# A change to a kernel

A Trainium2 kernel in Tile. Each change is traced through the code before it is run; then its result is given, and at the end why.

## The inputs

From the reference program:

~~~python
D_MODEL = 2048
BATCH = 1
SEQ = 256
DEPTH = 2
HEAD_DIM = 128
N_GROUPS = 4
HEADS_PER_GROUP = D_MODEL // (N_GROUPS * HEAD_DIM)
GROUP_WIDTH = HEADS_PER_GROUP * HEAD_DIM
DIFF_QK_DIM = HEAD_DIM // 2
Q_BLOCK = 128
MOBA_BLOCK = 256
MOBA_TOPK = 3
MOBA_Q_CHUNK = 32
ROPE_THETA = 10000.0
NORM_EPS = 1e-6
DIFF_SUBLN_EPS = 1e-5
FFN_HIDDEN = -(-8 * D_MODEL // (3 * 256)) * 256
SPLIT_SIZES = (GROUP_WIDTH, GROUP_WIDTH, GROUP_WIDTH, HEADS_PER_GROUP,
               GROUP_WIDTH, GROUP_WIDTH, GROUP_WIDTH,
               GROUP_WIDTH, GROUP_WIDTH, GROUP_WIDTH,
               GROUP_WIDTH, GROUP_WIDTH, GROUP_WIDTH)
IN_COLS = sum(SPLIT_SIZES)
kernel_name = 'hybrid_parallel_heads_fox_moba_diff_stickbreak'
_drawn_inputs = setup_inputs
def setup_inputs(seed: int = 0) -> dict:
    key = jax.random.key(seed)
    ks = jax.random.split(key, 16)
    f32 = jnp.float32
    def nrm(k, shape, scale):
        return jax.random.normal(k, shape, f32) * scale
    return {
        'x': nrm(ks[0], (BATCH, SEQ, D_MODEL), 1.0),
        'w_in': nrm(ks[1], (DEPTH, D_MODEL, IN_COLS), D_MODEL ** -0.5),
        'b_fgate': nrm(ks[2], (DEPTH, HEADS_PER_GROUP), 0.1),
        'w_out': nrm(ks[3], (DEPTH, D_MODEL, D_MODEL), D_MODEL ** -0.5),
        'diff_lq1': nrm(ks[4], (DEPTH, DIFF_QK_DIM), 0.1),
        'diff_lk1': nrm(ks[5], (DEPTH, DIFF_QK_DIM), 0.1),
        'diff_lq2': nrm(ks[6], (DEPTH, DIFF_QK_DIM), 0.1),
        'diff_lk2': nrm(ks[7], (DEPTH, DIFF_QK_DIM), 0.1),
        'diff_subln': 1.0 + nrm(ks[8], (DEPTH, HEAD_DIM), 0.02),
        'attn_norm': 1.0 + nrm(ks[9], (DEPTH, D_MODEL), 0.02),
        'w_gate': nrm(ks[10], (DEPTH, D_MODEL, FFN_HIDDEN), D_MODEL ** -0.5),
        'w_up': nrm(ks[11], (DEPTH, D_MODEL, FFN_HIDDEN), D_MODEL ** -0.5),
        'w_down': nrm(ks[12], (DEPTH, FFN_HIDDEN, D_MODEL), FFN_HIDDEN ** -0.5),
        'ffn_norm': 1.0 + nrm(ks[13], (DEPTH, D_MODEL), 0.02),
        'final_norm': 1.0 + nrm(ks[14], (D_MODEL,), 0.02),
    }
def setup_inputs(seed=0):
    import zlib
    import numpy as np
    out = dict(_drawn_inputs(seed))
    spreads = {}
    factors = {'b_fgate': 4.133, 'diff_subln': 5.739, 'ffn_norm': 3.142, 'final_norm': 2.795}
    for name, (base, spread) in spreads.items():
        noise = np.random.default_rng([zlib.crc32(name.encode()), seed]).standard_normal(out[name].shape)
        drawn = base * np.exp(spread * noise) if base else spread * noise
        out[name] = jnp.asarray(drawn.astype(out[name].dtype))
    for name, factor in factors.items():
        out[name] = (out[name] * factor).astype(out[name].dtype)
    return out
~~~

## The kernel

This version passes the check below.

~~~python
import math
from collections import deque
from contextlib import ExitStack
import numpy as np
import concourse.bass as bass
import concourse.tile as tile
from concourse import mybir
from concourse._compat import with_exitstack
F32 = mybir.dt.float32
F32R = mybir.dt.float32r
BF16 = mybir.dt.bfloat16
AF = mybir.ActivationFunctionType
ALU = mybir.AluOpType
AX = mybir.AxisListType.X
PSUM = bass.MemoryType.PSUM
P = 128
D = 2048
S = 256
DEPTH = 2
WARM = 9
NH = 4
HD = 128
GW = NH * HD
NJ = D // P
FFN = 5632
NF = FFN // P
GC = 512
NFC = FFN // GC
EPS = 1e-6
SUB_EPS = 1e-5
NEG = -3.0e38
ORDER = ("diff", "moba", "sb", "fox")
COL0 = {"fox": 0, "moba": 3 * GW + NH, "diff": 6 * GW + NH, "sb": 9 * GW + NH}
FG0 = 3 * GW
STATIONARY = {"fox": "q", "moba": "q", "diff": "q", "sb": "k"}
HEAD0 = {"fox": 0, "moba": 4, "diff": 8, "sb": 12}
def turned(n):
    return np.arange(n).reshape(n // GC, 4, 4, 32).transpose(0, 2, 1, 3).reshape(-1)
def columns(name, which):
    c0 = COL0[name] + "qkv".index(which) * GW
    order = np.arange(GW)
    if which != "v":
        order = order.reshape(NH, 4, 32).transpose(1, 0, 2).reshape(-1)
    return c0 + order
TABLES = {"moba": (0, 256), "diff": (1024, 128)}
C_ID = 1536
C_ONE = C_ID + P
C_U = C_ONE + P
C_SL = C_U + P
C_KEEP = C_SL + P
C_TRI = C_KEEP
C_NU = C_TRI + P
C_NONE = C_NU + P
C_MQ = C_NONE + P
C_MK = C_MQ + P
C_ALL = C_MK + P
def constants():
    c = np.zeros((P, C_ALL), np.float32)
    pos = np.arange(S, dtype=np.float32)
    for name, dim in (("moba", HD), ("diff", HD // 2)):
        inv = (1.0 / (np.float32(10000.0) ** (np.arange(0, dim, 2, dtype=np.float32) / np.float32(dim)))).astype(np.float32)
        ang = (pos[:, None] * inv[None, :]).astype(np.float32)
        at, n = TABLES[name]
        for m, f in enumerate((np.cos, np.sin)):
            tab = np.tile(f(ang).reshape(2, P, -1, 1, 32), (1, 1, 1, NH, 1)).reshape(2, P, n)
            c[:, at + 2 * n * m:at + 2 * n * m + 2 * n] = tab.transpose(1, 0, 2).reshape(P, 2 * n)
    i = np.arange(P)[:, None]
    j = np.arange(P)[None, :]
    for at, m in ((C_ID, i == j), (C_ONE, i == i + 0 * j), (C_U, i > j), (C_TRI, i <= j), (C_SL, i < j)):
        c[:, at:at + P] = m
    c[:, C_NU:C_NU + P] = -1.0 * (i >= j)
    c[:, C_NONE:C_NONE + P] = -1.0
    c[:, C_MQ:C_MQ + P] = np.where(j > i, NEG, 0.0)
    c[:, C_MK:C_MK + P] = np.where(j <= i, NEG, 0.0)
    return c
V_GA, V_GF, V_WF, V_SUB, V_B, V_LAM = 0, 16, 32, 96, 97, 104
V_LAYER = V_LAM + 4 * 64
V_ALL = DEPTH * V_LAYER
def lay_out(inp):
    pd, pf = turned(D), turned(FFN)
    x_t = np.ascontiguousarray(inp["x"][0].T[pd].reshape(NJ, P, S).transpose(1, 0, 2))
    vec = np.zeros((P, V_ALL), np.float32)
    blocks = np.empty((sum(n for _, _, n in plan()), P, 1024), np.float32)
    at = 0
    def put(w, rows, cols, wide):
        nonlocal at
        m = w[rows][:, cols] if not isinstance(cols, slice) else w[rows, cols]
        k = 1024 // wide
        nb = m.shape[0] // (k * P)
        blocks[at:at + nb] = m.reshape(nb, k, P, wide).transpose(0, 2, 1, 3).reshape(nb, P, 1024)
        at += nb
    for l in range(DEPTH):
        w_in, every = inp["w_in"][l][pd], slice(None)
        v = vec[:, l * V_LAYER:(l + 1) * V_LAYER]
        v[:, V_GA:V_GA + 16] = inp["attn_norm"][l][pd].reshape(16, P).T
        v[:, V_GF:V_GF + 16] = inp["ffn_norm"][l][pd].reshape(16, P).T
        v[:, V_WF:V_WF + 64] = w_in[:, FG0:FG0 + NH].reshape(16, P, NH).transpose(1, 0, 2).reshape(P, 64)
        v[:, V_SUB] = inp["diff_subln"][l]
        v[:, V_B:V_B + NH] = inp["b_fgate"][l]
        for n, name in enumerate(("diff_lq1", "diff_lk1", "diff_lq2", "diff_lk2")):
            v[:, V_LAM + 64 * n:V_LAM + 64 * (n + 1)] = inp[name][l]
        for kind, what, nb in plan():
            if what[0] != l:
                continue
            if kind == "in":
                put(w_in, every, columns(*what[1:]), GC)
            elif kind == "out":
                order = np.concatenate([HEAD0[g] * P + np.arange(GW) for g in ORDER])
                put(inp["w_out"][l], order[what[2] * 256:what[2] * 256 + 256], np.arange(what[1] * GC, what[1] * GC + GC), GC)
            elif kind == "ffn":
                c = slice(what[1] * GC, what[1] * GC + GC)
                for n, name in enumerate(("w_gate", "w_up")):
                    blocks[at:at + NJ, :, n * GC:n * GC + GC] = inp[name][l][:, c][pd].reshape(NJ, P, GC)
                at += NJ
            else:
                put(inp["w_down"][l], pf, slice(what[1] * GC, what[1] * GC + GC), GC)
    fin = np.ascontiguousarray(np.broadcast_to(inp["final_norm"], (P, D)))
    return {"x_t": x_t, "vec": vec, "w": blocks, "consts": constants(), "fin": fin}
OUT_ORDER = [(c, kb) for c in range(2) for kb in range(6)] + [(c, kb) for c in range(2) for kb in range(6, 8)]
OUT_ORDER += [(c, kb) for c in range(2, 4) for kb in range(8)]
def plan():
    out = []
    for l in range(DEPTH):
        for g in ORDER:
            out += [("in", (l, g, which), 8) for which in ("vqk" if g == ORDER[0] else "qkv")]
        out += [("out", (l, c, kb), 1) for c, kb in OUT_ORDER]
        out += [("ffn", (l, c), NJ) for c in range(NFC)]
        out += [("down", (l, c), NFC * 2) for c in range(4)]
    return out
@with_exitstack
def trunk(ctx: ExitStack, tc: tile.TileContext, x_t, vec, w, consts, fin, y):
    nc = tc.nc
    V, A, G, T = nc.vector, nc.scalar, nc.gpsimd, nc.tensor
    cp = ctx.enter_context(tc.tile_pool(name="cp", bufs=1))
    big = ctx.enter_context(tc.tile_pool(name="big", bufs=1))
    wp = ctx.enter_context(tc.tile_pool(name="wp", bufs=3))
    tp = ctx.enter_context(tc.tile_pool(name="tp", bufs=2))
    ps = ctx.enter_context(tc.tile_pool(name="ps", bufs=4, space=PSUM))
    dr = ctx.enter_context(tc.tile_pool(name="dr", bufs=2, space=bass.MemoryType.DRAM))
    ctx.enter_context(tc.manual_schedule())
    n_blocks = sum(n for _, _, n in plan())
    raws, halves = {}, {}
    RAW, SPLIT = 4, 3
    def load(b):
        raws[b] = wp.tile([P, 1024], F32, name=f"raw{b}", tag="raw", bufs=RAW)
        nc.sync.dma_start(raws[b], w[b])
    def split_parts(b, parts=1):
        raw = raws.pop(b)
        hi = wp.tile([P, 1024], F32R, name=f"hi{b}", tag="hi", bufs=SPLIT)
        lo = wp.tile([P, 1024], F32R, name=f"lo{b}", tag="lo", bufs=SPLIT)
        n = 1024 // parts
        for i in range(parts):
            c = slice(i * n, i * n + n)
            A.activation(hi[:, c], raw[:, c], AF.Copy)
            V.tensor_tensor(lo[:, c], raw[:, c], hi[:, c].bitcast(F32), op=ALU.subtract)
            yield
        halves[b] = (hi, lo)
    def split(b):
        for _ in split_parts(b):
            pass
    vecs = cp.tile([P, V_ALL], F32, name="vecs")
    x_all = big.tile([P, NJ, S], F32, name="x_all")
    xs = [x_all[:, j] for j in range(NJ)]
    con = cp.tile([P, C_KEEP], F32, name="con")
    con_in = big.tile([P, C_ALL - C_KEEP], F32, name="con_in", tag="t13")
    nc.scalar.dma_start(vecs[:, :V_GF], vec[:, :V_GF])
    beside = {b: [(x_all[:, 2 * b:2 * b + 2], x_t[:, 2 * b:2 * b + 2])] for b in range(1, NJ // 2)}
    for b, (to, of, c0, c1) in enumerate([(con, consts, C_ID, C_KEEP), (con, consts, 1024, C_ID), (con, consts, 0, 1024),
                                          (vecs, vec, V_GF, V_ALL)]):
        beside[NJ // 2 + b] = [(to[:, c0:c1], of[:, c0:c1])]
    beside[NJ // 2 + 4] = [(con_in, consts[:, C_KEEP:])]
    raws[0] = wp.tile([P, 1024], F32, name="raw0", tag="raw", bufs=RAW)
    for j in range(2):
        nc.sync.dma_start(xs[j], x_t[:, j])
        nc.sync.dma_start(raws[0][:, j * 512:j * 512 + 512], w[0][:, j * 512:j * 512 + 512])
    loaded, done_split = 1, 0
    def run_ahead(b):
        nonlocal loaded, done_split
        while done_split < min(b + SPLIT, n_blocks):
            while loaded < min(done_split + RAW, n_blocks):
                for to, of in beside.get(loaded, ()):
                    nc.sync.dma_start(to, of)
                load(loaded)
                loaded += 1
            if done_split < NJ // 2:
                parts = split_parts(done_split, 1 if done_split else 2)
                for j in range(2 * done_split, 2 * done_split + 2):
                    halves_of_x(j, vcol(0, V_GA + j))
                    next(parts, None)
                for _ in parts:
                    pass
            else:
                split(done_split)
            done_split += 1
    def cst(at, n=P):
        return con[:, at:at + n]
    ident = cst(C_ID)
    id_bf = cp.tile([P, P], BF16, name="id_bf")
    mq_bf = cp.tile([P, P], BF16, name="mq_bf")
    mk_bf = cp.tile([P, P], BF16, name="mk_bf")
    con_r = cp.tile([P, 4, P], F32R, name="con_r")
    tri_r, nu_r, none_r, one_r = (con_r[:, n] for n in range(4))
    def vcol(l, at, n=1):
        return vecs[:, l * V_LAYER + at:l * V_LAYER + at + n]
    evacs, background, spare = deque(), deque(), deque()
    def step(queue):
        if queue:
            try:
                next(queue[0])
            except StopIteration:
                queue.popleft()
                return step(queue)
    def tick():
        step(evacs)
        step(background)
        step(spare)
    def finish(steps):
        while True:
            try:
                next(steps)
            except StopIteration as e:
                return e.value
    def drain(queue):
        while queue:
            step(queue)
    xh = {}
    state = {}
    def new_norm():
        state["acc"] = tp.tile([P, S], F32, name="acc", tag="acc", bufs=1)
    def square_sum(j):
        if j == 0:
            A.activation(state["acc"], xs[0], AF.Square)
        else:
            sq = tp.tile([P, S], F32, name="sq", tag="sq")
            A.activation(sq, xs[j], AF.Square)
            G.tensor_tensor(state["acc"], state["acc"], sq, op=ALU.add)
    def halves_of_x(j, gain, E=V):
        xh[j] = big.tile([P, 2 * S], F32R, name=f"xh{j}", tag=f"xh{j}")
        A.activation(xh[j][:, :S], xs[j], AF.Copy, scale=gain)
        E.scalar_tensor_tensor(xh[j][:, S:], xs[j], gain, xh[j][:, :S].bitcast(F32), op0=ALU.mult, op1=ALU.subtract)
    def inv_sqrt(out, v, n):
        t = tp.tile([P, 2, 8], F32, name="isq", tag="isq")
        A.activation(t[:, 0, :n], v, AF.Ln)
        A.activation(t[:, 0, :n], t[:, 0, :n], AF.Exp, scale=-0.5)
        V.tensor_tensor(t[:, 1, :n], t[:, 0, :n], t[:, 0, :n], op=ALU.mult)
        V.tensor_tensor(t[:, 1, :n], t[:, 1, :n], v, op=ALU.mult)
        V.tensor_scalar(t[:, 1, :n], t[:, 1, :n], -0.5, 1.5, op0=ALU.mult, op1=ALU.add)
        V.tensor_tensor(out, t[:, 0, :n], t[:, 1, :n], op=ALU.mult)
    def norm_steps(tag="at"):
        acc = state["acc"]
        yield
        pst = ps.tile([P, 512], F32, name="pss", tag=tag)
        for t in range(2):
            T.matmul(pst[:, t:t + 1], acc[:, t * P:(t + 1) * P], cst(C_ONE, 1), start=t == 0, stop=t == 1)
        yield
        v = tp.tile([P, 2], F32, name="v", tag="nv")
        V.tensor_scalar(v, pst[:, :2], 1.0 / D, EPS, op0=ALU.mult, op1=ALU.add)
        rcol = tp.tile([P, 2], F32, name="rcol", tag="rcol")
        inv_sqrt(rcol, v, 2)
        state["rcol"] = rcol
    def attn_norm_steps(l):
        yield from norm_steps()
        rq = tp.tile([P, 2], F32, name="rq", tag="rq")
        V.tensor_scalar(rq, state["rcol"], HD ** -0.5, None, op0=ALU.mult)
        state["rq"] = rq
    block = 0
    def in_product():
        outs = [ps.tile([P, GC], F32, name=f"in{t}", tag="mm") for t in range(2)]
        for kb in range(8):
            rows_block(x_source, outs, kb, 8)
        return outs
    def x_source(k):
        while k not in xh:
            step(evacs)
        return xh[k]
    def rows_block(source, outs, kb, n_b):
        nonlocal block
        run_ahead(block)
        hi, lo = halves.pop(block)
        for kk in range(2):
            wh, wl = hi[:, kk * GC:(kk + 1) * GC], lo[:, kk * GC:(kk + 1) * GC]
            xk = source(2 * kb + kk)
            first, last = kb == 0 and kk == 0, kb == n_b - 1 and kk == 1
            for t in range(2):
                xhi, xlo = xk[:, t * P:(t + 1) * P], xk[:, S + t * P:S + (t + 1) * P]
                T.matmul(outs[t], xlo, wh, start=first, stop=False)
                T.matmul(outs[t], xhi, wl, start=False, stop=False)
                T.matmul(outs[t], xhi, wh, start=False, stop=last)
        block += 1
        tick()
    def gate_up_product(tag):
        nonlocal block
        outs = [[ps.tile([P, GC], F32, name=f"{n}{t}", tag=tag) for t in range(2)] for n in ("gate", "up")]
        for k in range(NJ):
            run_ahead(block)
            hi, lo = halves.pop(block)
            xk = x_source(k)
            for t in range(2):
                xhi, xlo = xk[:, t * P:(t + 1) * P], xk[:, S + t * P:S + (t + 1) * P]
                for st, wt, first, last in ((xlo, hi, k == 0, False), (xhi, lo, False, False), (xhi, hi, False, k == NJ - 1)):
                    for n in range(2):
                        T.matmul(outs[n][t], st, wt[:, n * GC:(n + 1) * GC], start=first, stop=last)
            block += 1
            tick()
        return outs
    def turn_steps(get, back=None):
        tr = tp.tile([P, 2, GC], F32, name="tr", tag="tr", bufs=1)
        for t in range(2):
            V.transpose(tr[:, t], get(t))
        yield
        mem = dr.tile([2, 4, 32, 4, P], F32, name="mem", tag="mem")
        nc.sync.dma_start(mem.rearrange("t i r g n -> (i r) t (g n)"), tr)
        yield
        yield
        if back is None:
            back = tp.tile([P, 8, 4, 32], F32, name="back", tag="back", bufs=1)
        for g in range(4):
            nc.sync.dma_start(back[32 * g:32 * g + 32].rearrange("r a k n -> r a (k n)"),
                              mem[:, :, :, g].rearrange("t i r n -> r (t i) n"))
        yield
        yield
        return back.rearrange("p a k n -> p k a n")
    heads = {}
    def tmp(n, shape, name, dtype=F32):
        return big.tile(shape, dtype, name=name, tag=f"t{n}")
    def q_or_k_steps(name, which, outs, to, ready):
        z = tp.tile([P, 2, GC], F32, name="z", tag="g", bufs=1)
        if name in TABLES:
            at, n = TABLES[name]
            halves_of = lambda a: a.rearrange("p (s h n) -> p s h n", h=2, n=n)
            ms = tp.tile([P, 2, GC], F32, name="ms", tag="tr", bufs=1)
            for m, out in enumerate((z, ms)):
                for t in range(2):
                    tab = con[:, at + (2 * m + t) * n:at + (2 * m + t) * n + n]
                    V.scalar_tensor_tensor(out[:, t].rearrange("p (s n) -> p s n", n=n),
                                           outs[t].rearrange("p (s n) -> p s n", n=n), state["rcol"][:, t:t + 1],
                                           tab[:, None, :].to_broadcast([P, GC // n, n]), op0=ALU.mult, op1=ALU.mult)
            yield
            zh, mh = (a.rearrange("p t (s h n) -> p (t s) h n", h=2, n=n) for a in (z, ms))
            V.tensor_tensor(zh[:, :, 0], zh[:, :, 0], mh[:, :, 1], op=ALU.subtract)
            V.tensor_tensor(zh[:, :, 1], zh[:, :, 1], mh[:, :, 0], op=ALU.add)
        else:
            r = state["rq" if which == "q" else "rcol"]
            for t in range(2):
                A.activation(z[:, t], outs[t], AF.Copy, scale=r[:, t:t + 1])
        yield
        if which == STATIONARY[name]:
            new = yield from turn_steps(lambda t: z[:, t])
            A.activation(to.rearrange("p h (a n) -> p h a n", n=32), new, AF.Copy)
            yield
        else:
            yield from turn_steps(lambda t: z[:, t], to.rearrange("p h s -> p (h s)").rearrange("p (a h n) -> p a h n", h=NH, n=32))
        ready[which] = True
    def softmax_steps(scores, scale, p0, p1, rs, pair_scale=None):
        s0, s1 = scores
        mx = tp.tile([P, 8], F32, name="mx", tag="mx")
        n = 4 // len(s0)
        for i, s in enumerate(s0):
            V.tensor_reduce(mx[:, n * i:n * i + n], s, axis=AX, op=ALU.max, negate=True)
        for i in range(2):
            V.tensor_reduce(mx[:, 4 + 2 * i:6 + 2 * i], s1[i], axis=AX, op=ALU.max, negate=True)
        if scale != 1.0:
            V.tensor_scalar(mx, mx, scale, None, op0=ALU.mult)
        yield
        sums = tp.tile([P, 8], F32, name="sums", tag="sums")
        for u in range(4):
            A.activation(p0[:, u], s0[u // n][:, u % n], AF.Exp, bias=mx[:, u:u + 1], scale=scale, accum_out=sums[:, u:u + 1])
        yield
        for u in range(4):
            A.activation(p1[:, u], s1[u // 2][:, u % 2], AF.Exp, bias=mx[:, 4 + u:5 + u], scale=scale,
                         accum_out=sums[:, 4 + u:5 + u])
        yield
        V.reciprocal(rs, sums)
    def transpose_steps(p0, p1, units, t0, t1):
        a = ps.tile([P, 2, S], F32, name="pta", tag="at")
        b = ps.tile([P, 2, P], F32, name="ptb", tag="at")
        for i, u in enumerate(units):
            T.transpose(a[:, i, :P], p0[:, u], ident)
            T.transpose(a[:, i, P:], p1[:, u, :P], ident)
            T.transpose(b[:, i], p1[:, u, P:], ident)
        yield
        A.activation(t0, a, AF.Copy)
        V.tensor_copy(t1, b)
        yield
    def new_mixed(name, hp):
        i = HEAD0[name] // 2 + hp
        return big.tile([P, 2, 2 * S], F32R, name=f"mix{i}", tag=f"m{i}")
    def mixed_done(name, hp, t):
        for c in range(2):
            heads[HEAD0[name] + 2 * hp + c] = t[:, c]
    def wait_for(ready):
        while "v" not in ready:
            yield
        return ready["v"]
    def pv_steps(name, t0, t1, ready):
        v = yield from wait_for(ready)
        outs = []
        for hp in range(2):
            o = ps.tile([P, 2, S], F32, name="po", tag="at")
            for i in range(2):
                h = 2 * hp + i
                T.matmul(o[:, i], v[:, 0, h * P:(h + 1) * P], t0[:, h], start=i == 0, stop=False)
                T.matmul(o[:, i, P:], v[:, 1, h * P:(h + 1) * P], t1[:, h], start=False, stop=i == 1)
            outs.append(o)
        yield
        for hp, o in enumerate(outs):
            m = new_mixed(name, hp)
            A.activation(m[:, :, :S], o, AF.Copy)
            V.tensor_tensor(m[:, :, S:], o, m[:, :, :S].bitcast(F32), op=ALU.subtract)
            mixed_done(name, hp, m)
        yield
    def gate_steps(l):
        for _ in range(50):
            yield
        acc = big.tile([P, NH, S], F32, name="gacc", tag="m0")
        wf = tp.tile([P, NJ, NH], F32, name="wf", tag="wf", bufs=1)
        V.tensor_tensor(wf, vcol(l, V_WF, 64).rearrange("p (j h) -> p j h", h=NH),
                        vcol(l, V_GA, 16)[:, :, None].to_broadcast([P, NJ, NH]), op=ALU.mult)
        yield
        for j in range(NJ):
            for i in range(2):
                h, g = i, 2 + i
                if j == 0:
                    V.tensor_scalar(acc[:, h], xs[j], wf[:, j, h:h + 1], None, op0=ALU.mult)
                    G.tensor_scalar(acc[:, g], xs[j], wf[:, j, g:g + 1], None, op0=ALU.mult)
                else:
                    V.scalar_tensor_tensor(acc[:, h], xs[j], wf[:, j, h:h + 1], acc[:, h], op0=ALU.mult, op1=ALU.add)
                    t = tp.tile([P, S], F32, name="gt", tag="gt", bufs=1)
                    G.tensor_scalar(t, xs[j], wf[:, j, g:g + 1], None, op0=ALU.mult)
                    G.tensor_tensor(acc[:, g], acc[:, g], t, op=ALU.add)
                yield
        state["gate", l] = yield from gate_end_steps(l, acc)
    def gate_end_steps(l, acc):
        pf = ps.tile([P, 2, 256], F32, name="pf", tag="at")
        for t in range(2):
            for h in range(NH):
                T.matmul(pf[:, t, h:h + 1], acc[:, h, t * P:(t + 1) * P], cst(C_ONE, 1), start=t == 0 and h == 0,
                         stop=t == 1 and h == NH - 1)
        yield
        f = tp.tile([P, 2, NH], F32, name="f", tag="f", bufs=1)
        e = tp.tile([P, 2, NH], F32, name="e", tag="e", bufs=1)
        for t in range(2):
            V.scalar_tensor_tensor(f[:, t], pf[:, t, :NH], state["rcol"][:, t:t + 1], vcol(l, V_B, NH),
                                   op0=ALU.mult, op1=ALU.add)
        A.activation(e, f, AF.Abs)
        A.activation(e, e, AF.Exp, scale=-1.0)
        A.activation(e, e, AF.Ln, bias=1.0)
        yield
        ls = tp.tile([P, 2, NH], F32, name="ls", tag="ls", bufs=1)
        V.scalar_tensor_tensor(ls, f, 0.0, e, op0=ALU.min, op1=ALU.subtract)
        hi = tp.tile([P, 2, NH], F32R, name="ls_hi", tag="ls_hi", bufs=1)
        V.tensor_copy(hi, ls)
        V.tensor_tensor(ls, ls, hi.bitcast(F32), op=ALU.subtract)
        return hi.bitcast(F32), ls
    def fox_steps(l, q, k, ready):
        while ("gate", l) not in state:
            yield
        ls = state["gate", l]
        p0, p1 = tmp(7, [P, 4, P], "p0"), tmp(6, [P, 4, S], "p1")
        t0, t1 = tmp(10, [P, 4, S], "t0"), tmp(11, [P, 4, P], "t1")
        d0 = tmp(12, [P, 2, NH, P], "d0", F32R)
        d1 = [tmp(t, [P, NH, S], f"d1{t}", F32R) for t in (13, 8)]
        for i in range(2):
            for h in range(NH):
                V.tensor_scalar(d0[:, i, h], cst(C_U), ls[i][:, 0, h:h + 1], None, op0=ALU.mult)
                V.tensor_scalar(d1[i][:, h], cst(C_ONE, S), ls[i][:, 1, h:h + 1], None, op0=ALU.mult)
            yield
        s0 = ps.tile([P, NH, P], F32, name="s0", tag="at")
        for h in range(NH):
            T.matmul(s0[:, h], q[:, h, :P], k[:, h, :4], start=h == 0, stop=False)
        for i in range(2):
            T.matmul(s0, tri_r, d0[:, i], start=False, stop=False)
        for h in range(NH):
            T.matmul(s0[:, h], id_bf, mq_bf, start=False, stop=h == NH - 1)
        yield
        s1 = []
        for n in range(2):
            s = ps.tile([P, 2, S], F32, name=f"s1{n}", tag="at")
            of = slice(2 * n, 2 * n + 2)
            for c in range(2):
                T.matmul(s[:, c], q[:, 2 * n + c, P:], k[:, 2 * n + c], start=c == 0, stop=False)
            for i in range(2):
                T.matmul(s[:, :, :P], one_r, d0[:, i, of], start=False, stop=False)
                T.matmul(s, tri_r, d1[i][:, of], start=False, stop=False)
            for c in range(2):
                T.matmul(s[:, c, P:], id_bf, mq_bf, start=False, stop=c == 1)
            s1.append(s)
            yield
        rs = tp.tile([P, 8], F32, name="rs", tag="rs")
        yield from softmax_steps(([s0], s1), 1.0, p0, p1, rs)
        yield from finish_softmax("fox", p0, p1, rs, t0, t1, ready)
    def finish_softmax(name, p0, p1, rs, t0, t1, ready):
        for u in range(4):
            V.tensor_scalar(p0[:, u], p0[:, u], rs[:, u:u + 1], None, op0=ALU.mult)
            V.tensor_scalar(p1[:, u], p1[:, u], rs[:, 4 + u:5 + u], None, op0=ALU.mult)
        yield
        for hp in range(2):
            yield from transpose_steps(p0, p1, (2 * hp, 2 * hp + 1), t0[:, 2 * hp:2 * hp + 2], t1[:, 2 * hp:2 * hp + 2])
        yield from pv_steps(name, t0, t1, ready)
    def moba_steps(l, q, k, ready):
        p0, p1 = tmp(7, [P, 4, P], "p0"), tmp(6, [P, 4, S], "p1")
        t0, t1 = tmp(10, [P, 4, S], "t0"), tmp(11, [P, 4, P], "t1")
        scores = yield from score_steps([(q[:, h], k[:, h]) for h in range(NH)], 1)
        rs = tp.tile([P, 8], F32, name="rs", tag="rs")
        yield from softmax_steps(scores, HD ** -0.5, p0, p1, rs)
        yield from finish_softmax("moba", p0, p1, rs, t0, t1, ready)
    def score_steps(units, banks):
        n = 4 // banks
        s0 = [ps.tile([P, n, P], F32, name=f"s0{i}", tag="at") for i in range(banks)]
        for c in range(n):
            for i in range(banks):
                qu, ku = units[n * i + c]
                T.matmul(s0[i][:, c], qu[:, :P], ku[:, :4], start=c == 0, stop=False)
        for c in range(n):
            for i in range(banks):
                T.matmul(s0[i][:, c], id_bf, mq_bf, start=False, stop=c == n - 1)
        yield
        s1 = [ps.tile([P, 2, S], F32, name=f"s1{i}", tag="at") for i in range(2)]
        for c in range(2):
            for i in range(2):
                qu, ku = units[2 * i + c]
                T.matmul(s1[i][:, c], qu[:, P:], ku, start=c == 0, stop=False)
        for c in range(2):
            for i in range(2):
                T.matmul(s1[i][:, c, P:], id_bf, mq_bf, start=False, stop=c == 1)
        yield
        return s0, s1
    def diff_steps(l, q, k, ready):
        t0, t1 = tmp(10, [P, 4, S], "t0"), tmp(11, [P, 4, P], "t1")
        nlam = state["nlam", l]
        for hp in range(2):
            p0, p1 = tmp(7 + 2 * hp, [P, 4, P], f"p0{hp}"), tmp(6 + 2 * hp, [P, 4, S], f"p1{hp}")
            units = [(q[s * 64:(s + 1) * 64, h], k[s * 64:(s + 1) * 64, h]) for s in range(2) for h in (2 * hp, 2 * hp + 1)]
            scores = yield from score_steps(units, 2)
            rs = tp.tile([P, 8], F32, name="rs", tag="rs")
            yield from softmax_steps(scores, (HD // 2) ** -0.5, p0, p1, rs)
            second = rs.rearrange("p (t s h) -> p t s h", t=2, s=2)[:, :, 1]
            V.tensor_scalar(second, second, nlam, None, op0=ALU.mult)
            for i in range(2):
                for pt, o in ((p0, 0), (p1, 4)):
                    V.tensor_scalar(pt[:, i], pt[:, i], rs[:, o + i:o + i + 1], None, op0=ALU.mult)
                    V.scalar_tensor_tensor(pt[:, i], pt[:, 2 + i], rs[:, o + 2 + i:o + 3 + i], pt[:, i],
                                           op0=ALU.mult, op1=ALU.add)
            yield
            yield
            yield from transpose_steps(p0, p1, (0, 1), t0[:, 2 * hp:2 * hp + 2], t1[:, 2 * hp:2 * hp + 2])
        v = yield from wait_for(ready)
        os_ = tmp(12, [P, 2, NH, P], "os")
        sq = tmp(13, [P, 2, NH, P], "osq")
        ss = tp.tile([P, 2, NH], F32, name="ss", tag="ss")
        po = []
        for t in range(2):
            o = ps.tile([P, NH, P], F32, name=f"on{t}", tag="at")
            for h in range(NH):
                vh = [v[:, c, h * P:(h + 1) * P] for c in range(2)]
                T.matmul(o[:, h], t0[:, h, t * P:(t + 1) * P], vh[0], start=h == 0, stop=t == 0 and h == NH - 1)
                if t:
                    T.matmul(o[:, h], t1[:, h], vh[1], start=False, stop=h == NH - 1)
            po.append(o)
        yield
        for t in range(2):
            A.activation(sq[:, t], po[t], AF.Square)
            V.tensor_reduce(ss[:, t], sq[:, t], axis=AX, op=ALU.add)
        yield
        V.tensor_scalar(ss, ss, 1.0 / HD, SUB_EPS, op0=ALU.mult, op1=ALU.add)
        ro = tp.tile([P, 2, NH], F32, name="ro", tag="ro")
        inv_sqrt(ro.rearrange("p t h -> p (t h)"), ss.rearrange("p t h -> p (t h)"), 8)
        yield
        for t in range(2):
            V.tensor_tensor(os_[:, t], po[t], ro[:, t, :, None].to_broadcast([P, NH, P]), op=ALU.mult)
        yield
        gs = state["gsub", l]
        for hp in range(2):
            o = ps.tile([P, 2, S], F32, name="ot", tag="at")
            for i in range(2):
                for t in range(2):
                    T.transpose(o[:, i, t * P:(t + 1) * P], os_[:, t, 2 * hp + i], ident)
            m = new_mixed("diff", hp)
            yield
            A.activation(m[:, :, :S], o, AF.Copy, scale=gs)
            V.scalar_tensor_tensor(m[:, :, S:], o, gs, m[:, :, :S].bitcast(F32), op0=ALU.mult, op1=ALU.subtract)
            mixed_done("diff", hp, m)
            yield
    def sb_steps(l, q, k, ready):
        e0, e1 = tmp(6, [P, 4, S], "e0"), tmp(7, [P, 4, P], "e1")
        n0, n1 = tmp(8, [P, 4, S], "n0"), tmp(9, [P, 4, P], "n1")
        t0, t1 = tmp(10, [P, 4, S], "t0"), tmp(11, [P, 4, P], "t1")
        z0 = []
        for i in range(2):
            z = ps.tile([P, 2, S], F32, name=f"z{i}", tag="at")
            for c in range(2):
                h = 2 * i + c
                T.matmul(z[:, c], k[:, h, :P], q[:, h], start=c == 0, stop=c == 1)
            z0.append(z)
        z1 = ps.tile([P, 4, P], F32, name="z1", tag="at")
        for h in range(NH):
            T.matmul(z1[:, h], k[:, h, P:], q[:, h, 4:], start=h == 0, stop=h == NH - 1)
        yield
        for i in range(2):
            A.activation(e0[:, 2 * i:2 * i + 2], z0[i], AF.Abs)
        A.activation(e1, z1, AF.Abs)
        yield
        A.activation(e0, e0, AF.Exp, scale=-1.0)
        A.activation(e1, e1, AF.Exp, scale=-1.0)
        yield
        A.activation(e0, e0, AF.Ln, bias=1.0)
        A.activation(e1, e1, AF.Ln, bias=1.0)
        yield
        for i in range(2):
            V.scalar_tensor_tensor(n0[:, 2 * i:2 * i + 2], z0[i], 0.0, e0[:, 2 * i:2 * i + 2], op0=ALU.max, op1=ALU.add)
        V.scalar_tensor_tensor(n1, z1, 0.0, e1, op0=ALU.max, op1=ALU.add)
        strict = cst(C_SL)[:, None, :].to_broadcast([P, NH, P])
        V.tensor_tensor(n0[:, :, :P], n0[:, :, :P], strict, op=ALU.mult)
        V.tensor_tensor(n1, n1, strict, op=ALU.mult)
        yield
        h0, h1 = tmp(12, [P, 4, S], "h0", F32R), tmp(13, [P, 4, P], "h1", F32R)
        l0, l1 = tmp(6, [P, 4, S], "l0", F32R), tmp(7, [P, 4, P], "l1", F32R)
        for hi, lo, full in ((h0, l0, n0), (h1, l1, n1)):
            A.activation(hi, full, AF.Copy)
            V.tensor_tensor(lo, full, hi.bitcast(F32), op=ALU.subtract)
        yield
        yield
        for i in range(2):
            of = slice(2 * i, 2 * i + 2)
            for a, b in ((h0, h1), (l0, l1)):
                T.matmul(z0[i], nu_r, a[:, of], start=False, stop=False, skip_group_check=True)
                T.matmul(z0[i][:, :, P:], none_r, b[:, of], start=False, stop=False, skip_group_check=True)
            for c in range(2):
                T.matmul(z0[i][:, c, :P], id_bf, mk_bf, start=False, stop=c == 1, skip_group_check=True)
        for b in (h1, l1):
            T.matmul(z1, nu_r, b, start=False, stop=False, skip_group_check=True)
        for h in range(NH):
            T.matmul(z1[:, h], id_bf, mk_bf, start=False, stop=h == NH - 1, skip_group_check=True)
        yield
        for i in range(2):
            A.activation(t0[:, 2 * i:2 * i + 2], z0[i], AF.Exp)
        A.activation(t1, z1, AF.Exp)
        yield
        yield from pv_steps("sb", t0, t1, ready)
    STEPS = {"fox": fox_steps, "moba": moba_steps, "diff": diff_steps, "sb": sb_steps}
    def setup_steps():
        while loaded < 16:
            yield
        V.tensor_copy(id_bf, ident)
        V.tensor_copy(mq_bf, con_in[:, C_MQ - C_KEEP:C_MQ - C_KEEP + P])
        V.tensor_copy(mk_bf, con_in[:, C_MK - C_KEEP:C_MK - C_KEEP + P])
        A.activation(con_r[:, :3], con_in[:, :3 * P].rearrange("p (n c) -> p n c", n=3), AF.Copy)
        A.activation(one_r, cst(C_ONE), AF.Copy)
        yield
        e = tp.tile([P, DEPTH, 2], F32, name="le", tag="le", bufs=1)
        for l in range(DEPTH):
            lv = vcol(l, V_LAM, 256).rearrange("p (a b d) -> p a b d", a=2, b=2)
            pr = tp.tile([P, 2, 64], F32, name="pr", tag="pr", bufs=1)
            V.tensor_tensor(pr, lv[:, :, 0], lv[:, :, 1], op=ALU.mult)
            V.tensor_reduce(e[:, l], pr, axis=AX, op=ALU.add)
        yield
        A.activation(e, e, AF.Exp)
        yield
        for l in range(DEPTH):
            init = 0.8 - 0.6 * math.exp(-0.3 * l)
            nl = cp.tile([P, 1], F32, name=f"nlam{l}")
            V.tensor_tensor(nl, e[:, l, 1:2], e[:, l, 0:1], op=ALU.subtract)
            V.tensor_scalar(nl, nl, -init, None, op0=ALU.add)
            state["nlam", l] = nl
            gs = cp.tile([P, 1], F32, name=f"gsub{l}")
            V.tensor_scalar(gs, vcol(l, V_SUB), 1.0 - init, None, op0=ALU.mult)
            state["gsub", l] = gs
        yield
    def first_squares():
        for j in range(NJ):
            square_sum(j)
            if j % 2:
                yield
    def attention(l):
        if l == 0:
            evacs.append(first_squares())
        evacs.append(attn_norm_steps(l))
        for n, name in enumerate(ORDER):
            at = 3 * (n % 2)
            qk = {which: tmp(at + i, [P, NH, S], which) for i, which in enumerate("qk")}
            vt = tmp(at + 2, [P, 2, GW], "v")
            ready = {}
            def v_part():
                outs = in_product()
                if n:
                    drain(evacs)
                evacs.append(v_steps(vt, outs, ready))
                if n:
                    drain(evacs)
            def pairs():
                for which in "qk":
                    evacs.append(q_or_k_steps(name, which, in_product(), qk[which], ready))
            if n == 0:
                if l == 0:
                    background.append(setup_steps())
                spare.append(gate_steps(l))
                v_part()
                pairs()
                background.append(group_steps(l, name, qk, ready))
            else:
                pairs()
                background.append(group_steps(l, name, qk, ready))
                v_part()
    def v_steps(vt, outs, ready):
        for t in range(2):
            A.activation(vt[:, t], outs[t], AF.Copy, scale=state["rcol"][:, t:t + 1])
        ready["v"] = vt
        yield
    def by_heads(name, which, a):
        if which == STATIONARY[name]:
            return a
        return a.rearrange("p h s -> p (h s)").rearrange("p (a h n) -> p h a n", h=NH, n=32)
    def group_steps(l, name, qk, ready):
        while "q" not in ready or "k" not in ready:
            yield
        yield from STEPS[name](l, *(by_heads(name, which, qk[which]) for which in "qk"), ready)
    def add_turned(n, outs, gain):
        new = yield from turn_steps(lambda t: outs[t])
        of = x_all[:, 4 * n:4 * n + 4].rearrange("p k (a n) -> p k a n", n=32)
        V.tensor_tensor(of, of, new, op=ALU.add)
        for j in range(4 * n, 4 * n + 4):
            halves_of_x(j, gain(j))
            square_sum(j)
            if j % 2:
                yield
    def row(n):
        return x_all[:, 4 * n:4 * n + 4].rearrange("p k s -> p (k s)").rearrange("p (t c) -> p t c", t=2)
    def row_steps(n):
        c = tp.tile([P, 8, 4, 32], F32, name="c", tag="back", bufs=1)
        A.activation(c, x_all[:, 4 * n:4 * n + 4].rearrange("p k (a n) -> p a k n", n=32), AF.Copy)
        yield
        tr = tp.tile([P, 8, P], F32, name="trb", tag="tr", bufs=1)
        for t in range(2):
            V.transpose(tr[:, 4 * t:4 * t + 4].rearrange("p a n -> p (a n)"),
                        c[:, 4 * t:4 * t + 4].rearrange("p a k n -> p (a k n)"))
        yield
        mem = dr.tile([8, 32, 4, P], F32, name="memb", tag="mem")
        for g in range(4):
            nc.sync.dma_start(mem[:, :, g].rearrange("a c n -> c a n"), tr[32 * g:32 * g + 32])
        yield
        yield
        nc.sync.dma_start(row(n), mem.rearrange("(t i) c g n -> (i c) t (g n)", t=2))
        yield
    def out_projection(l):
        order = [HEAD0[g] + h for g in ORDER for h in range(NH)]
        new_norm()
        xh.clear()
        def source(k):
            if order[k] not in heads:
                drain(background)
            return heads[order[k]]
        outs = {}
        for n, kb in OUT_ORDER:
            if kb == 0:
                outs[n] = [ps.tile([P, GC], F32, name=f"po{t}", tag="mm") for t in range(2)]
            rows_block(source, outs[n], kb, 8)
            if kb == 7:
                evacs.append(add_turned(n, outs[n], lambda j: vcol(l, V_GF + j)))
        heads.clear()
    def ffn(l):
        act = {}
        def act_steps(c, gates, ups):
            g = tp.tile([P, 2, GC], F32, name="g", tag="g", bufs=1)
            for t in range(2):
                r = state["rcol"][:, t:t + 1]
                A.activation(g[:, t], gates[t], AF.Silu, scale=r)
                V.scalar_tensor_tensor(g[:, t], ups[t], r, g[:, t], op0=ALU.mult, op1=ALU.mult)
            yield
            new = yield from turn_steps(lambda t: g[:, t])
            for i in range(2):
                n = 2 * c + i
                a = big.tile([P, 2, 2 * S], F32R, name=f"act{n}", tag=f"m{n}" if n < 8 else f"t{n - 8}")
                ah, al = (a[:, :, h * S:(h + 1) * S].rearrange("p k (a n) -> p k a n", n=32) for h in range(2))
                A.activation(ah, new[:, 2 * i:2 * i + 2], AF.Copy)
                V.tensor_tensor(al, new[:, 2 * i:2 * i + 2], ah.bitcast(F32), op=ALU.subtract)
                for k in range(2):
                    act[2 * n + k] = a[:, k]
                yield
        def source(k):
            while k not in act:
                step(evacs)
            return act[k]
        last = l + 1 == DEPTH
        evacs.append(norm_steps("mm"))
        for c in range(NFC):
            evacs.append(act_steps(c, *gate_up_product(("at", "mm")[c % 2])))
            if last and 2 <= c < 6:
                evacs.append(row_steps(c - 2))
        new_norm()
        xh.clear()
        ssq = tp.tile([P, 2, 4], F32, name="ssq", tag="isq")
        gains = {}
        for n in range(4):
            outs = [ps.tile([P, GC], F32, name=f"po{t}", tag="mm") for t in range(2)]
            for kb in range(NF // 2):
                rows_block(source, outs, kb, NF // 2)
                if last and kb == 4:
                    gains[n] = big.tile([P, GC], F32, name=f"fin{n}", tag=f"xh{n}")
                    nc.sync.dma_start(gains[n], fin[:, n * GC:n * GC + GC])
            if not last:
                evacs.append(add_turned(n, outs, lambda j: vcol(l + 1, V_GA + j)))
            elif n < 3:
                evacs.append(last_steps(n, outs, ssq, gains[n]))
        if last:
            final_norm(outs, ssq, gains[3])
    def last_steps(n, outs, ssq, gain):
        x = row(n)
        for t in range(2):
            V.tensor_tensor(x[:, t], x[:, t], outs[t], op=ALU.add)
        yield
        junk = tp.tile([P, 2, GC], F32, name="junk", tag="tr", bufs=1)
        for t in range(2):
            A.activation(junk[:, t], x[:, t], AF.Square, accum_out=ssq[:, t, n:n + 1])
        yield
        V.tensor_tensor(x, x, gain[:, None, :].to_broadcast([P, 2, GC]), op=ALU.mult)
        if n == 2:
            A.activation(tp.tile([P, 1], F32, name="pre", tag="pre", bufs=1), cst(C_ONE, 1), AF.Sqrt)
        yield
    def final_norm(outs, ssq, gain):
        drain(evacs)
        x = row(3)
        junk = tp.tile([P, 2, GC], F32, name="junk", tag="tr", bufs=1)
        for t in range(2):
            V.tensor_tensor(x[:, t], x[:, t], outs[t], op=ALU.add)
            A.activation(junk[:, t], x[:, t], AF.Square, accum_out=ssq[:, t, 3:4])
        end = tp.tile([P, 2, GC], F32, name="end", tag="g", bufs=1)
        V.tensor_tensor(end[:, 0], x[:, 0], gain, op=ALU.mult)
        v = tp.tile([P, 2], F32, name="v", tag="nv")
        V.tensor_reduce(v, ssq, axis=AX, op=ALU.add)
        V.tensor_scalar(v, v, 1.0 / D, EPS, op0=ALU.mult, op1=ALU.add)
        r = tp.tile([P, 2, 2], F32, name="rf", tag="rf", bufs=1)
        A.activation(r[:, 0], v, AF.Sqrt)
        V.reciprocal(r[:, 0], r[:, 0])
        V.tensor_tensor(r[:, 1], r[:, 0], r[:, 0], op=ALU.mult)
        V.scalar_tensor_tensor(r[:, 1], r[:, 1], -0.5, v, op0=ALU.mult, op1=ALU.mult)
        V.scalar_tensor_tensor(r[:, 0], r[:, 1], 1.5, r[:, 0], op0=ALU.add, op1=ALU.mult)
        for n in range(4):
            x = row(n) if n < 3 else end
            for t in range(2):
                to = y[:, t, n * GC:n * GC + GC]
                if n == 3 and t == 1:
                    V.scalar_tensor_tensor(end[:, t], row(3)[:, t], r[:, 0, t:t + 1], gain, op0=ALU.mult, op1=ALU.mult)
                    nc.sync.dma_start(to, x[:, t])
                elif t == 0 or n == 3:
                    V.tensor_scalar(x[:, t], x[:, t], r[:, 0, t:t + 1], None, op0=ALU.mult)
                    nc.sync.dma_start(to, x[:, t])
                else:
                    A.activation(x[:, t], x[:, t], AF.Copy, scale=r[:, 0, t:t + 1])
                    nc.scalar.dma_start(to, x[:, t])
    zero = tp.tile([P, 2 * S], BF16, name="zero", tag="g", bufs=1)
    pre = tp.tile([P, 1], F32, name="pre", tag="pre", bufs=1)
    G.memset(pre, 0.0)
    A.activation(pre, pre, AF.Copy)
    V.memset(zero, 0.0)
    pz = ps.tile([P, 2 * S], F32, name="pz", tag="at")
    for n in range(WARM):
        T.matmul(pz, zero[:, :P], zero, start=n == 0, stop=n == WARM - 1)
    new_norm()
    for l in range(DEPTH):
        attention(l)
        out_projection(l)
        ffn(l)
def kernel(**inputs):
    import concourse.bacc as bacc
    from concourse.bass_utils import run_bass_kernel_spmd
    nc = bacc.Bacc("TRN2", target_bir_lowering=False, num_devices=1)
    arrays = lay_out({k: np.asarray(v) for k, v in inputs.items()})
    args = [nc.dram_tensor(n, a.shape, F32, kind="ExternalInput").ap() for n, a in arrays.items()]
    y = nc.dram_tensor("y", (P, 2, D), F32, kind="ExternalOutput").ap()
    with tile.TileContext(nc) as tc:
        trunk(tc, *args, y)
    r = run_bass_kernel_spmd(nc, [arrays], core_ids=[0])
    out = np.ascontiguousarray(r.results[0]["y"].transpose(1, 0, 2).reshape(S, D))
    return out[None]
~~~

## The check

Each version is built for the chip and then run in the instruction-level simulator with its race detector on. The run must end, and the outputs must be finite and agree with the reference within bounds. A version can fail by a data race, a semaphore race, a deadlock, NaN or inf, wrong values, a read of memory that it has not written, or a refusal by the build. The simulator fills memory that was never written with NaN and refuses most reads of bytes that still belong to an earlier tile. Tile gives a tile its slot at its first write; tiles of one tag take their slots in the order in which the code first writes them, while other ready work may be reordered; a deadlock over slots is found when the kernel is built. The race detector takes semaphore waits and drains, with what follows from them, as order. Queue order serves between TensorE's matmuls and transposes, except in the row-tile case below; on another engine it does not order a compute instruction's write after an earlier compute instruction's read, whatever the distance. It also counts as data races, when nothing orders them, two engines on one PSUM bank and 32-partition quadrant, reads included; two matmuls from different row tiles of one tiling mode into one bank and quadrant; and two Pool instructions in which different Q7 cores both read or both write the same 16 partitions, the cores being counted from each operand's start partition. A wait on an engine's compute instruction covers its earlier compute instructions. Most reads of SBUF or PSUM bytes last written under another tensor's name are refused, padding included.

## Change 1, to the kernel above

~~~diff
--- before.py
+++ after.py
@@ -104,6 +104,8 @@
                 continue
             if kind == "in":
                 put(w_in, every, columns(*what[1:]), GC)
+            elif kind == "first":
+                put(w_in, slice(what[3] * 256, what[3] * 256 + 256), columns(*what[1:3]), GC)
             elif kind == "out":
                 order = np.concatenate([HEAD0[g] * P + np.arange(GW) for g in ORDER])
                 put(inp["w_out"][l], order[what[2] * 256:what[2] * 256 + 256], np.arange(what[1] * GC, what[1] * GC + GC), GC)
@@ -122,7 +124,10 @@
     out = []
     for l in range(DEPTH):
         for g in ORDER:
-            out += [("in", (l, g, which), 8) for which in ("vqk" if g == ORDER[0] else "qkv")]
+            if g == ORDER[0]:
+                out += [("first", (l, g, which, kb), 1) for kb in range(8) for which in "vqk"]
+            else:
+                out += [("in", (l, g, which), 8) for which in "qkv"]
         out += [("out", (l, c, kb), 1) for c, kb in OUT_ORDER]
         out += [("ffn", (l, c), NJ) for c in range(NFC)]
         out += [("down", (l, c), NFC * 2) for c in range(4)]
@@ -164,11 +169,11 @@
     con = cp.tile([P, C_KEEP], F32, name="con")
     con_in = big.tile([P, C_ALL - C_KEEP], F32, name="con_in", tag="t13")
     nc.scalar.dma_start(vecs[:, :V_GF], vec[:, :V_GF])
-    beside = {b: [(x_all[:, 2 * b:2 * b + 2], x_t[:, 2 * b:2 * b + 2])] for b in range(1, NJ // 2)}
+    beside = {3 * p: [(x_all[:, 2 * p:2 * p + 2], x_t[:, 2 * p:2 * p + 2])] for p in range(1, NJ // 2)}
     for b, (to, of, c0, c1) in enumerate([(con, consts, C_ID, C_KEEP), (con, consts, 1024, C_ID), (con, consts, 0, 1024),
                                           (vecs, vec, V_GF, V_ALL)]):
-        beside[NJ // 2 + b] = [(to[:, c0:c1], of[:, c0:c1])]
-    beside[NJ // 2 + 4] = [(con_in, consts[:, C_KEEP:])]
+        beside[4 + 3 * b] = [(to[:, c0:c1], of[:, c0:c1])]
+    beside[16] = [(con_in, consts[:, C_KEEP:])]
     raws[0] = wp.tile([P, 1024], F32, name="raw0", tag="raw", bufs=RAW)
     for j in range(2):
         nc.sync.dma_start(xs[j], x_t[:, j])
@@ -182,9 +187,10 @@
                     nc.sync.dma_start(to, of)
                 load(loaded)
                 loaded += 1
-            if done_split < NJ // 2:
+            if done_split < 3 * NJ // 2 and done_split % 3 == 0:
                 parts = split_parts(done_split, 1 if done_split else 2)
-                for j in range(2 * done_split, 2 * done_split + 2):
+                p = 2 * done_split // 3
+                for j in range(p, p + 2):
                     halves_of_x(j, vcol(0, V_GA + j))
                     next(parts, None)
                 for _ in parts:
@@ -639,7 +645,7 @@
         yield from pv_steps("sb", t0, t1, ready)
     STEPS = {"fox": fox_steps, "moba": moba_steps, "diff": diff_steps, "sb": sb_steps}
     def setup_steps():
-        while loaded < 16:
+        while loaded < 20:
             yield
         V.tensor_copy(id_bf, ident)
         V.tensor_copy(mq_bf, con_in[:, C_MQ - C_KEEP:C_MQ - C_KEEP + P])
@@ -670,7 +676,8 @@
         for j in range(NJ):
             square_sum(j)
             if j % 2:
-                yield
+                for _ in range(3):
+                    yield
     def attention(l):
         if l == 0:
             evacs.append(first_squares())
@@ -694,8 +701,14 @@
                 if l == 0:
                     background.append(setup_steps())
                 spare.append(gate_steps(l))
-                v_part()
-                pairs()
+                outs = {which: [ps.tile([P, GC], F32, name=f"in{t}", tag="at" if which == "k" else "mm") for t in range(2)]
+                        for which in "vqk"}
+                for kb in range(8):
+                    for which in "vqk":
+                        rows_block(x_source, outs[which], kb, 8)
+                evacs.append(v_steps(vt, outs["v"], ready))
+                for which in "qk":
+                    evacs.append(q_or_k_steps(name, which, outs[which], qk[which], ready))
                 background.append(group_steps(l, name, qk, ready))
             else:
                 pairs()
~~~

### Trace

1. The hunks in order.
- `lay_out`: kind "first" packs one 256-row block of w_in.
- `plan`: the first group's 24 blocks are interleaved as v, q, k for each kb.
- `beside`: x pairs load beside blocks 3p; constants beside 4, 7, 10, 13; con_in beside 16.
- `run_ahead`: halves of x are made at splits 0, 3, ..., 21.
- `setup_steps`: waits for 20 loads.
- `first_squares`: three yields per pair.
- `attention`, n == 0: three products are open together, v and q in PSUM tag "mm", k in tag "at"; their evacuations are queued after all 24 blocks.

2. Do weight blocks and consumers agree? The plan gives `("first", (l, g, which, kb), 1) for kb in range(8) for which in "vqk"`, and the loop is `for kb in range(8): for which in "vqk": rows_block(...)`. Block 0 is v kb 0, block 10 is v... 10 = 3*3+1, so q kb 3; block 23 is k kb 7. `what[1:3]` is (g, which) and `what[3]` is kb. The slice has 256 rows of 512 columns; k = 2, nb = 1, one block. The total stays 24. The packing agrees.

3. Is x present when used? Keys 3..21 for x do not collide with 4, 7, 10, 13, 16. `while loaded < min(done_split + RAW, n_blocks)` loads up to done_split+3 before a split, and loading block 3p issues its x pair first. At done_split = 3, p = 2 and the pair is x 2, 3; at 21, p = 14 and the pair is 14, 15. rows_block at block 3p reads xh[2p], xh[2p+1], and run_ahead has split through 3p+2 by then. Split 0 takes two parts, j = 0 and 1, so both halves are made. Gains are V_GA, columns 0..15, loaded by `vecs[:, :V_GF]`. This closes.

4. Squares: with three yields, the pair p is squared at tick 3p+1, after block 3p, whose x is loaded. Pair 7 comes at tick 22. Ticks 23 and 24 take the remaining yields. Those ticks follow blocks 22 and 23.

5. Constants: setup waits for loaded 20, con_in is beside 16, and vecs' rest is beside 13, so its reads follow their DMAs. The gate helper starts after 50 ticks and its wf read follows block 13's load. The diff group runs only after setup in `background`. Closed.

6. PSUM tags, layer 0. The pool has bufs=4 for each of "at" and "mm", eight banks in all. In "at", pz is slot 0, k's in0 and in1 are slots 1 and 2, and pst would be slot 3. In "mm", v's two are slots 0 and 1, q's two are slots 2 and 3. All four "mm" slots are taken from blocks 0 and 1 onward. Accumulation groups are each in their own bank, so interleaving v, q and k does not clear another group's written bits: the Trainium skill's "PSUM — Partial Sum Buffer" confines a first matmul's clear to its own bank and quadrants.

7. Who next takes "mm"? After `evacs.append(v_steps(vt, outs["v"], ready))` and the two q_or_k appends there is no tick and no drain. For moba, `pairs()` runs `in_product()`, whose tiles are tag "mm". rows_block at block 24 writes `T.matmul(outs[t], xlo, wh, start=first, ...)` before its tick. That first write needs v's slot 0, whose read in v_steps has not yet been issued.

8. Could the read still come later and free it? The evacs queue after tick 24 is: first_squares (suspended on its last yield), attn_norm_steps, v_steps, q steps, k steps. All 16 xh are present, so x_source steps nothing. Tick 25, after block 24's matmuls: first_squares ends and norm_steps takes its first step to the bare yield. Tick 26, after block 25's matmuls: pst and its matmuls are written. Tick 27, after block 26's matmuls: v, rcol, rq, then v_steps reads the v banks with `scale=state["rcol"][:, t:t + 1]`.

9. The dependency ring follows. Moba's q first matmul waits for the v bank's release. That release waits for the ScalarE read in v_steps. That read needs rcol, rcol needs pst, and the pst matmul stands on TensorE behind the q matmuls of blocks 24 and 25. The Trainium skill's tensor page says MATMULs start and complete in program order, so an in-order TensorE stream closes the ring. The slot 3 of "at" for pst is free; it is only the position in the stream that blocks.

10. Can scheduling break the ring? Pst depends only on acc, complete at tick 22, so pulling its matmuls ahead of block 24 would open it. However, the body runs under `tc.manual_schedule()`, whose name speaks for written order within an engine; its implementation is not printed. The former code never needed such pulling: norm's pst was written at tick 10, v_steps at tick 11, and k's product, the first to reuse v's banks, began at block 16.

11. Layer 1, checked briefly. The down product n = 3 holds two "mm" slots. Block v kb 0 takes n = 2's banks, and its tick runs `V.transpose(tr[:, t], get(t))` of add_turned(3) before q kb 0 writes n = 3's banks. That order is sound. "at" is free, since all act steps have run. Norm completes well before tick 24. The moba q product again precedes v_steps in the text, but there the reads need only earlier TensorE work.

12. Values and spaces: no SBUF tile is added, and k's evacuation reads two "at" banks by the same legal engines as before. The diff group's at-tiles are written only after `ready` has q and k, so those banks have been read.

13. Weighing: layout, x timing, constants and accumulation hold. The riskiest point is the reuse of v's "mm" banks at block 24 while pst and v_steps come at ticks 26 and 27. If TensorE keeps the written order, the build should find a slot deadlock, before any value is computed. Only a reordering of pst ahead of the blocked matmuls would let it pass. The forecast is a deadlock.

Verdict before the run: it deadlocks (chance of passing: 24 in 100).

### Result

The version deadlocked.

~~~text
DeadlockException: Deadlock detected!
Tile in0_695 (needed by I-703, InstMatmult from kernel.py::292) is waiting for a slot of tag 'mm' of pool 'ps' (bufs=4); all of that tag's slots are held by in0_107, in0_109, in1_108, in1_110.
Tile hi27_717 (needed by I-719, InstActivation from kernel.py::159) is waiting for a slot of tag 'hi' of pool 'wp' (bufs=3); all of that tag's slots are held by hi24_658, hi25_676, hi26_699.
Tile raw31_736 (needed by I-737, InstDMACopy from kernel.py::151) is waiting for a slot of tag 'raw' of pool 'wp' (bufs=4); all of that tag's slots are held by raw27_656, raw28_674, raw29_697, raw30_715.
If the tiles on a line above must be live at the same time, raise bufs= for their tag or give some of them another tag.
  line 883, in kernel: with tile.TileContext(nc) as tc:
~~~

## Trying a fix

Steps 7 to 9 found it: in0_695 is moba's first q tile at block 24, and in0_107, in1_108, in0_109, in1_110 are the v and q banks whose reads are unwritten. The hi27 and raw31 lines follow. Draining `evacs` before `pairs()` supplies those reads.

~~~diff
--- before.py
+++ after.py
@@ -710,4 +710,5 @@
                 for which in "qk":
                     evacs.append(q_or_k_steps(name, which, outs[which], qk[which], ready))
+                drain(evacs)
                 background.append(group_steps(l, name, qk, ready))
             else:
~~~

The drain writes pst, rcol and every read of the v, q and k banks ahead of block 24, so the ring cannot form. Pst takes the fourth "at" slot, which is free. The diff group now starts at tick 25, several ticks sooner; sb still waits for its own k near tick 72, so the later use of "at" beside the gate keeps its places. The remaining risk is a second slot or ordering fault that the deadlock hid. Chance of passing: 87 in 100.

The patched version passed the check.

The run confirms that `drain(evacs)` removes the deadlock and that the check finds no second fault behind it; the patched version was not run on a chip. The patch cures the fault. It writes more ahead than v's banks need: the turning steps of q and k, through DRAM, also come before block 24, so their overlap with moba's first blocks in the written order is given up.

## Why change 1 failed

The rule comes from the check's text: a tile takes its slot at its first write, so the read that releases the slot must not depend on work that waits for that write. "mm" has four slots.

Before the change `pst` came at tick 10 and v's read at tick 11, while k's product first reused v's banks at block 16.

On a chip. The build stops while the instructions are being ordered, so no program exists and nothing reaches a chip.

The trace in hindsight. The forecast was right, and the cause is the real one. Steps 7 to 9 decided it.

Step 10 is false in "pulling its matmuls ahead of block 24 would open it", and step 13 repeats this with "Only a reordering of pst ahead of the blocked matmuls would let it pass". `run_ahead(25)` writes the copy into `hi27` before tick 27's activations on ScalarE, and that copy waits for block 24's matmuls to release hi24. Moving `pst` alone leaves that ring closed while ScalarE keeps its order.

Step 10 also leaned on the unprinted `manual_schedule`. The message settles that the written order was not rearranged enough to escape.

In step 11, the reading that v and q may take layer 1's "mm" banks at kb 0 agrees with the patched version's pass. Its remark on moba's q product preceding `v_steps` stays untested, because the drain changes that order in layer 1 too.

To carry over. When products are interleaved and their evacuations queued afterwards, list who holds each slot of the tag at the next first write. Then check that neither the releasing read nor any instruction it needs stands, on its own engine, behind that write or behind work that waits for it. Where that holds, and the read does not depend on that write or on work that waits for it, by data or for a slot, either, the read may be written after the write.
